# A change to a kernel

A Trainium2 kernel in raw Bass. Each change is traced through the code before it is run; then its result is given, and at the end why.

## The inputs

From the reference program:

~~~python
D_MODEL = 1024
BATCH = 1
SEQ = 256
DEPTH = 2
GRID_W = 64
CTX_LEN = 256
N_MOD = 9
NA_HEADS = 8
HEAD_DIM = 64
NA_WIDTH = NA_HEADS * HEAD_DIM
NA_KH = 8
NA_KW = 16
POOL_GROUPS = 4
POOL_CH = 128
POOL_WIDTH = POOL_GROUPS * POOL_CH
POOL_WINDOWS = (2, 4, 8, 16)
MIX_WIDTH = NA_WIDTH + POOL_WIDTH
IN_WIDTH = 3 * NA_WIDTH + POOL_WIDTH
D_FF = 2816
ROPE_THETA = 10000.0
ROPE_PAIRS = HEAD_DIM // 4
RMS_EPS = 1e-6
NEG_INF = -1e30
DEPTH_2 = 4
CHUNK = 64
N_MIXERS = 3
N_GLA = (DEPTH_2 + 2) // 3
N_MLA = (DEPTH_2 + 1) // 3
N_CONV = DEPTH_2 // 3
ALPHA = (2 * DEPTH_2) ** 0.25
BETA = (8 * DEPTH_2) ** -0.25
LN_EPS = 1e-5
PLE_DIM = 256
D_FF_2 = 4 * D_MODEL
MAX_OFFSET = 4096
GLA_HEADS = 4
GLA_DK = D_MODEL // 2 // GLA_HEADS
GLA_DV = D_MODEL // GLA_HEADS
GLA_GATE_RANK = 16
GLA_TAU = 16.0
GLA_HK = GLA_HEADS * GLA_DK
GLA_HV = GLA_HEADS * GLA_DV
GLA_SPLITS = [GLA_HK, 2 * GLA_HK, 2 * GLA_HK + GLA_HV, 2 * GLA_HK + GLA_HV + D_MODEL]
MLA_HEADS = 8
MLA_NOPE = 128
def setup_inputs(seed=0):
    out = dict(first_inputs(seed))
    for name, value in second_inputs(seed + 1).items():
        if name != "x":
            out[name + "_2"] = value
    return out
def setup_inputs(seed=0):
    import zlib
    import numpy as np
    out = dict(_drawn_inputs(seed))
    spreads = {}
    factors = {'b_mod': 3.867,
     'na_rpb': 8.0,
     'pool_scale': 3.437,
     'gla_b_gate_2': 7.887,
     'gla_norm_g_2': 8.0,
     'mla_q_norm_2': 8.0,
     'mla_kv_norm_2': 8.0}
    for name, (base, spread) in spreads.items():
        noise = np.random.default_rng([zlib.crc32(name.encode()), seed]).standard_normal(out[name].shape)
        drawn = base * np.exp(spread * noise) if base else spread * noise
        out[name] = __import__('jax').numpy.asarray(drawn.astype(out[name].dtype))
    for name, factor in factors.items():
        out[name] = (out[name] * factor).astype(out[name].dtype)
    return out
~~~

## The kernel

This version passes the check below. Parts that the changes do not touch are left out, as marked.

~~~python
from contextlib import ExitStack
import numpy as np
import concourse.bass as bass
from concourse import mybir
F32 = mybir.dt.float32
F32R = mybir.dt.float32r
I32 = mybir.dt.int32
ALU = mybir.AluOpType
ACT = mybir.ActivationFunctionType
AX = mybir.AxisListType
P = 128
D = 1024
DK = D // P
T = 256
TT = 2 * T
# ... lines 16 to 20 left out
GRID_W = 64
# ... lines 22 to 29 left out
GLA_HEADS, GLA_DK, GLA_DV, GLA_RANK, GLA_TAU = 4, 128, 256, 16, 16.0
# ... lines 31 to 34 left out
RAW, CUT = 4, 2
# ... lines 36 to 42 left out
        self.sem, self.n = sem, 0
# ... lines 44 to 51 left out
        self.rows = None
        self.lag = (0, 0)
        self.root = None
# ... lines 55 to 165 left out
def build(nc, A, out, upto=99):
    with ExitStack() as ctx:
        def sb(name, shape, dt=F32, scope=ctx):
            return scope.enter_context(nc.sbuf_tensor(name, shape, dt))
# ... lines 170 to 176 left out
        xt = sb("xt", [P, DK, TT])
# ... lines 178 to 192 left out
        picks = sb("picks", [P, 4, P])
        fac = sb("fac", [P, DK, 2])
# ... lines 195 to 197 left out
        banks = ctx.enter_context(nc.psum_tensor("bank", [P, 8, 512], F32))
        bank = [banks[:, i, :] for i in range(8)]
# ... lines 200 to 286 left out
        def walk(who, e):
# ... lines 288 to 318 left out
            def load(n, i, step, src, kt=DK, width=SC, view=None):
                if not sp:
                    return
                dst = w_raw[:, n % RAW, 0:kt, 0:width] if view is None else view(w_raw[:, n % RAW, :, :])
# ... lines 323 to 328 left out
                e.dma_start(dst, s).then_inc(landed[n % RAW], 16)
            def cut(m, i=None, step=0, halves=(0, 1)):
                if total and m >= total[0]:
                    return
                for half in halves:
# ... lines 334 to 341 left out
                    if dve:
                        e.wait_ge(S.hi_ready.sem, val(2 * m + half + 1, i, 2 * step))
                        e.tensor_tensor(lo, raw, hi.bitcast(F32), ALU.subtract).then_inc(S.lo_ready.sem, 1)
# ... lines 345 to 383 left out
            def mod_rows(i, j, per):
# ... lines 385 to 405 left out
                if dve:
# ... lines 407 to 409 left out
                    e.tensor_copy(at.rows[:, j % 2, :], b).then_inc(S.mod_rows.sem, 1)
# ... lines 411 to 504 left out
            def cut_hidden(i, p, per, n, base):
# ... lines 506 to 509 left out
                for m in range(2):
                    if dve:
                        e.wait_ge(S.hidden_hi.sem, val(base[1] + 2 * p + m + 1, i, 2 * per))
                        e.tensor_tensor(hidden_at(h_lo_f, p, m, i, per, n), tmp_y[:, m, 0:n],
                                        hidden_at(h_hi_f, p, m, i, per, n).bitcast(F32), ALU.subtract).then_inc(S.hidden_lo.sem, 1)
# ... lines 515 to 570 left out
            def to_z(n, add=False):
                def evict(i, p, per, used, b, ms):
                    for m in ms:
                        dst = part(z_f, (2 * p + m) * TT, i, 2 * per * TT, n)
                        if act and not add:
                            e.wait_ge(S.slot_used.sem, used(m))
                            e.activation(dst, b[m][:, 0:n], ACT.Copy).then_inc(S.act_evicted.sem, 1)
                        if dve and add:
                            e.wait_ge(S.slot_used.sem, used(m))
                            e.tensor_tensor(dst, dst, b[m][:, 0:n], ALU.add).then_inc(S.dve_evicted.sem, 1)
                return evict
            def copy_to(flat, width, n, scale=1.0, func=ACT.Copy):
                def evict(i, p, per, used, b, ms):
                    if act:
                        for m in ms:
                            e.wait_ge(S.slot_used.sem, used(m))
                            e.activation(part(flat, (2 * p + m) * width, i, 2 * per * width, n), b[m][:, 0:n],
                                         func, scale=scale).then_inc(S.act_evicted.sem, 1)
# ... lines 589 to 591 left out
            def token_major(w, first_col, slots, n, dst, between=None):
# ... lines 593 to 599 left out
                for s in range(slots):
# ... lines 601 to 620 left out
                    if dve:
                        e.wait_ge(S.slot_used.sem, 2 * nn + 2)
                        for t in range(tb):
                            e.tensor_copy(dst(t, s), bank[s % 2 * tb + t][:, 0:SC]).then_inc(S.dve_evicted.sem, 1)
# ... lines 625 to 628 left out
            def group_sums(dst, src, n, start, stop):
                w = n // 4
                for g in range(4):
                    mm = e.matmul(dst[32 * g:32 * g + 32, 0:w], ones[:, 0:32], src[:, g * w:g * w + w], start=start, stop=stop)
                mm.then_inc(S.pe.sem, 1)
            def spread(dst, small, n):
                w = n // 4
# ... lines 636 to 641 stand in the diff
                        if k >= 2:
                            e.wait_ge(S.pe.sem, S.pe.n if after_pairs and k % 2 == 0 else S.pe.n - 1)
                        if ready:
                            e.wait_ge(ready[0].sem, ready[1])
# ... lines 646 to 654 left out
            def pair_sum(src, k, n, square, ready):
                pair = tmp_g[:, :, 0:n]
                if square:
                    if act:
# ... lines 659 to 661 left out
                        e.activation(pair, src(slice(k, k + 2)), ACT.Square).then_inc(S.act.sem, 1)
                    S.act.n += 1
                if dve:
# ... lines 665 to 670 left out
                    x, y = (pair[:, 0, :], pair[:, 1, :]) if square else (src(k), src(k + 1))
                    e.tensor_tensor(pair[:, 0, :], x, y, ALU.add).then_inc(S.dve.sem, 1)
                S.dve.n += 1
                if pe:
                    e.wait_ge(S.dve.sem, S.dve.n)
                    group_sums(bank[6], pair[:, 0, :], n, k == 0, False)
# ... lines 677 to 680 left out
            def z_sums(n, by, square):
                base = by.n
                def sums(p):
                    if 2 * p + 2 < DK:
                        pair_sum(lambda k: z[:, k, 0:n], 2 * p, n, square, (by, base + 2 * p + 2))
                        return
# ... lines 687 to 693 stand in the diff
                    e.activation(small, bank[6][:, 0:n // 4], ACT.Sqrt, bias=stat[:, eps:eps + 1], scale=scale).then_inc(S.act.sem, 1)
                S.act.n += 1
                if dve:
                    e.wait_ge(S.act.sem, S.act.n)
                    e.reciprocal(small, small).then_inc(S.dve.sem, 1)
# ... lines 699 to 709 stand in the diff
                return [(s, slice(s * T, s * T + T)) for s in range(n // T)]
            def fetch_table(func):
                if act:
                    e.activation(stat[:, 2:3], stat[:, 8:9], func)
            def factor(layer, g_row, chunk, add, times):
                if dve:
                    g = vec("norm_g", (layer * 6 + g_row) * DK, DK).unsqueeze(2).to_broadcast([P, DK, 2])
# ... lines 717 to 723 stand in the diff
                else:
                    border()
                    column_sums(lambda k: xt[:, k, 0:n], DK, n, True)
                at.x_ready = None
                inverse_root(n, 1.0, 0, to)
            def pre_norm(layer, g_row, chunk, n, summed=False):
                if not summed:
                    pre_sums(n)
                elif act or dve:
                    e.wait_ge(S.mod_done.sem, S.mod_done.n)
                factor(layer, g_row, chunk + 1, 1.0, None)
                if dve:
                    e.wait_ge(S.dve.sem, S.dve.n)
# ... lines 737 to 749 stand in the diff
                            e.activation(a_hi[:, k, c], z[:, k, c], ACT.Identity, bias=shift[:, k, s:s + 1]).then_inc(S.act.sem, 1)
                        S.act.n += 1
                        scaled[j] = S.act.n
                    if j >= lag:
                        k, s, c = tiles[j - lag]
                        if dve:
                            e.wait_ge(S.act.sem, scaled[j - lag])
                            e.scalar_tensor_tensor(out=a_lo[:, k, c], in0=z[:, k, c], scalar=shift[:, k, s:s + 1],
                                                   in1=a_hi[:, k, c].bitcast(F32), op0=ALU.add,
                                                   op1=ALU.subtract).then_inc(S.dve.sem, 1)
# ... lines 760 to 762 left out
            def post_norm(layer, g_row, chunk, n, times):
                border()
                inverse_root(n, 1.0, 0)
                factor(layer, g_row, chunk, None, times)
                if dve:
# ... lines 768 to 778 stand in the diff
                        e.tensor_tensor(xt[:, k, c], xt[:, k, c], z[:, k, c], ALU.add).then_inc(S.dve.sem, 1)
                S.dve.n += 2 * len(tiles)
                each = n // T
                at.x_ready = [min(base + 2 * ((k + 1) * each - 1) + 3, S.dve.n) for k in range(DK)]
            def hidden_ready(tiles):
# ... lines 784 to 787 left out
            def ffn(layer, f, n, mod_a, mod_down, mod_b, mod_down_b=0):
                pre_norm(layer, 4 * f, 6 * f, n, layer == 0 and f == 0)
                parts = [(0, 16), (16, FT - 16)] if n == TT else [(0, FT)]
# ... lines 791 to 806 left out
            def attention(pairs, keys, biased, bias, scores, values, p_buf, pt_buf, out_at, finish):
# ... lines 808 to 814 left out
                def score(u):
                    return banks[:, 2 * (u % 2):2 * (u % 2) + 2, 0:span(u)]
                def turned_bank(u):
                    return banks[:, 4:6, 0:span(u)]
# ... lines 819 to 828 left out
                for t in range(U + 3):
                    if pe:
# ... lines 831 to 841 left out
                        if 0 <= t - 2 < U:
                            u = t - 2
                            pair, q = u // 2, u % 2
                            e.wait_ge(S.turned.sem, b_turn + u + 1)
                            if q == 0 and pair >= 2:
                                e.wait_ge(S.o_lo_done.sem, b_lo + pair - 1)
                            blocks = span(u) // P
                            order = [(kb, m) for kb in range(blocks) for m in range(2)] if side_by_side else [(kb, m) for m in range(2) for kb in range(blocks)]
                            for kb, m in order:
                                rows, col = out_at(q, m)
                                mm = e.matmul(bank[6 + pair % 2][rows, col:col + P], values(pair, m, kb), pt_buf[:, u % 2, m, kb * P:kb * P + P],
                                              start=kb == 0, stop=kb == blocks - 1)
                            mm.then_inc(S.mixed.sem, 1)
                    if dve:
# ... lines 856 to 873 left out
                        if t >= 3 and (t - 3) % 2:
                            pair = (t - 3) // 2
                            e.wait_ge(S.o_hi_done.sem, b_hi + pair + 1)
                            e.tensor_tensor(finish(pair, a_lo), o_view(pair, side_by_side), finish(pair, a_hi).bitcast(F32),
                                            ALU.subtract).then_inc(S.o_lo_done.sem, 1)
                    if act:
# ... lines 880 to 889 left out
                        if t >= 3 and (t - 3) % 2:
                            pair = (t - 3) // 2
                            e.wait_ge(S.mixed.sem, b_mix + t - 2)
                            e.activation(finish(pair, a_hi), o_view(pair, side_by_side), ACT.Copy).then_inc(S.o_hi_done.sem, 1)
# ... lines 894 to 905 left out
            def o_view(pair, side_by_side):
                if side_by_side:
                    return bank[6 + pair % 2][:, 0:T]
                return bank[6 + pair % 2].rearrange("p (m t) -> p m t", t=T)
            def side_load(dst, src):
                if pool:
                    e.dma_start(dst, src).then_inc(side_sem, 16)
# ... lines 913 to 915 left out
            def begin():
                if pool:
                    e.memset(ones[:, :], 1.0 / D).then_inc(S.pool.sem, 1)
                    e.memset(picks[:, :, :], 0.0).then_inc(S.pool.sem, 1)
                    e.wait_ge(S.pool.sem, 2)
                    for g in range(4):
                        e.memset(picks[32 * g:32 * g + 1, g, :], 1.0).then_inc(S.pool.sem, 1)
# ... lines 923 to 929 left out
                def table_load(dst, src):
                    if act:
                        e.dma_start(dst, src).then_inc(table_sem, 16)
# ... lines 933 to 963 left out
                if act:
                    e.wait_ge(S.dve.sem, S.dve.n)
                    e.wait_ge(S.pool.sem, S.pool.n)
                    e.activation(c_pad[:, :, 0], vec("c", 0, DK), ACT.Silu).then_inc(S.act.sem, 1)
                    e.activation(c_pad[:, :, 1], vec("c_ctx", 0, DK), ACT.Silu).then_inc(S.act.sem, 1)
# ... lines 969 to 971 left out
            def turn_x():
                if pe:
                    side_wait()
                for j, (k, s) in enumerate((k, s) for k in range(DK) for s in range(2)):
# ... lines 976 to 983 left out
                    if dve and s == 0:
                        e.wait_ge(S.pe.sem, S.pe.n)
                        e.tensor_copy(xt[:, k, 0:T], bank[j % 4][:, 0:T]).then_inc(by.sem, 1)
                    if act and s == 1:
                        e.wait_ge(S.pe.sem, S.pe.n)
                        e.activation(xt[:, k, T:TT], bank[j % 4][:, 0:T], ACT.Copy).then_inc(by.sem, 1)
# ... lines 990 to 1028 left out
            def mask_bias():
                if dve:
                    side_wait()
                    for q in range(2):
                        rows = bias[:, q, :, :].rearrange("p h (r c) -> p (h r) c", c=GRID_W)
                        e.tensor_tensor(rows, rows, Z["na_mask"][:, :].unsqueeze(1).to_broadcast([P, NA_HEADS * ROWS, GRID_W]),
# ... lines 1035 to 1037 left out
            def pool_windows(n):
# ... lines 1039 to 1046 left out
                views = [(lambda t: t[:, 0:320].rearrange("p (r c) -> p r c", r=ROWS), GRID_W, Z["pool_row"], slice(0, T), ROWS)]
                if n == TT:
                    views.append((lambda t: t[:, 320:592].rearrange("p (r c) -> p r c", r=1), T, Z["pool_ctx"], slice(T, TT), 1))
                for g, w in enumerate(POOL_WINDOWS):
                    for of, length, inv, tok, rows in views:
                        a, b = of(Z["pool_a"]), of(Z["pool_b"])
                        u = ut[:, g, tok].rearrange("p (r c) -> p r c", r=rows)
# ... lines 1054 to 1061 left out
                        step(lambda: e.tensor_tensor(b[:, :, 0:length], a[:, :, o:o + length],
                                                     inv[:, g, :].unsqueeze(1).to_broadcast([P, rows, length]), ALU.mult))
                        step(lambda: e.tensor_tensor(u, b[:, :, 0:length], u, ALU.subtract))
            def pool_products(layer, n):
                base_p, base_a, base_d = S.pe.n, S.act.n, S.dve.n
                for g in range(4):
                    b = bank[6 + g % 2][:, 0:n]
                    scale = vec("pool_scale", layer * 4 + g)
# ... lines 1070 to 1076 left out
                    if act:
                        e.wait_ge(S.pe.sem, base_p + g + 1)
                        e.activation(a_hi[:, 4 + g, 0:n], b, ACT.Copy, scale=scale).then_inc(S.act.sem, 1)
                    if dve:
                        e.wait_ge(S.act.sem, base_a + g + 1)
                        e.scalar_tensor_tensor(out=a_lo[:, 4 + g, 0:n], in0=b, scalar=scale, in1=a_hi[:, 4 + g, 0:n].bitcast(F32),
                                               op0=ALU.mult, op1=ALU.subtract).then_inc(S.dve.sem, 1)
# ... lines 1084 to 1086 left out
            def mix(layer, last):
                n = T if last else TT
                pre_norm(layer, 2, 3, TT)
# ... lines 1090 to 1105 left out
                gemm(w, [(0, DK)], 2, 2, a_op(n), copy_to(qk_f, TT, n, HEAD_DIM ** -0.5), S.act_evicted)
                gemm(w, [(0, DK)], 2, 2, a_op(TT), copy_to(qk_f[:, 4 * TT:], TT, TT), S.act_evicted, first_col=NA_WIDTH)
                qk_done = S.act_evicted.n
                gemm(w, [(0, DK)], 2, 2, a_op(n), copy_to(ut[:].rearrange("p a t -> p (a t)"), TT, n), S.act_evicted,
# ... lines 1110 to 1113 left out
                token_major(w, 2 * NA_WIDTH, 2, TT, lambda t, s: v_na[:, t, s * SC:(s + 1) * SC], mask_bias())
# ... lines 1115 to 1118 left out
                def head_rows(m):
                    return slice(m * HEAD_DIM, (m + 1) * HEAD_DIM)
                def na_out(q, m):
                    return head_rows(m), q * P
                def na_values(first):
                    return lambda pair, m, kb: v_na[:, first + kb, (2 * pair + m) * HEAD_DIM:(2 * pair + m + 1) * HEAD_DIM]
                attention(NA_HEADS // 2, (TT, TT), (T, T), lambda pair, q: bias[:, q, 2 * pair:2 * pair + 2, :],
                          lambda pair, m, q: [(qk[head_rows(m), pair, q * P:q * P + P], qk[head_rows(m), 4 + pair, :])],
                          na_values(0), prob, probT, na_out, lambda pair, buf: buf[:, pair, 0:T])
                if not last:
                    if not pool:
                        border(but=S.pool)
                    attention(NA_HEADS // 2, (T, T), None, None,
                              lambda pair, m, q: [(qk[head_rows(m), pair, T + q * P:T + q * P + P], qk[head_rows(m), 4 + pair, T:TT])],
                              na_values(2), prob, probT, na_out, lambda pair, buf: buf[:, pair, T:TT])
# ... lines 1134 to 1148 left out
            def cut_x():
                done = {}
                for k in range(DK):
                    if act:
# ... lines 1153 to 1155 left out
                        e.activation(a_hi[:, k, 0:T], xt[:, k, 0:T], ACT.Copy).then_inc(S.act.sem, 1)
                    S.act.n += 1
                    if dve:
                        e.wait_ge(S.act.sem, S.act.n)
                        e.tensor_tensor(a_lo[:, k, 0:T], xt[:, k, 0:T], a_hi[:, k, 0:T].bitcast(F32), ALU.subtract).then_inc(S.dve.sem, 1)
# ... lines 1161 to 1163 left out
            def product_norm(w, kgs, rhs, row):
# ... lines 1165 to 1170 left out
                    e.wait_ge(S.dve_evicted.sem, last[1] - lag[1])
                wm = matrix(w) if sp else None
                tile = lambda t: z[:, t, 0:T]
                pair_sum = lambda p: tmp_y[:, p % 2, 0:T]
# ... lines 1175 to 1181 stand in the diff
                def evict(t, b, used):
                    if dve:
                        e.wait_ge(S.slot_used.sem, used)
                        if t < 6:
                            e.scalar_tensor_tensor(out=tile(t), in0=xt[:, t, 0:T], scalar=ALPHA, in1=b[:, 0:T], op0=ALU.mult,
# ... lines 1187 to 1201 left out
                def shift_pair(p):
                    if dve:
# ... lines 1204 to 1206 left out
                        for t in (2 * p, 2 * p + 1):
                            if p < 3:
                                e.tensor_tensor(tile(t), tile(t), centre, ALU.subtract).then_inc(S.dve.sem, 1)
                            else:
                                e.scalar_tensor_tensor(out=tile(t), in0=xt[:, t, 0:T], scalar=ALPHA, in1=centre, op0=ALU.mult,
                                                       op1=ALU.subtract).then_inc(S.dve.sem, 1)
# ... lines 1213 to 1236 left out
                def total_of(dst, src, by, count, start=False, stop=False):
                    if pe:
                        e.wait_ge(by.sem, count)
                        if dst is centre_sum:
                            e.matmul(dst, ones[:, :], src, start=start, stop=stop).then_inc(S.pe.sem, 1)
                        else:
                            group_sums(dst, src, T, start, stop)
# ... lines 1244 to 1279 left out
                for p in range(4):
                    b = bank[2 * (p % 2):2 * (p % 2) + 2]
                    for g, (k0, kt) in enumerate(kgs):
# ... lines 1283 to 1301 left out
                        if p == 1 and g == 0:
                            if act:
                                e.wait_ge(S.pe.sem, S.pe.n)
                                e.activation(centre, centre_sum, ACT.Copy, scale=4.0).then_inc(S.act.sem, 1)
# ... lines 1306 to 1336 left out
                total_of(power, tmp_g[:, 1, T:TT], S.act, squared[4], stop=True)
                if act:
                    e.wait_ge(S.pe.sem, of_mean)
                    e.activation(mean_s, mean[:, 0:quarter], ACT.Copy).then_inc(S.act.sem, 1)
                S.act.n += 1
# ... lines 1342 to 1353 stand in the diff
                    e.wait_ge(S.act.sem, S.act.n)
                    e.tensor_tensor(mean_2, mean_s, mean_s, ALU.mult).then_inc(S.dve.sem, 1)
                    e.wait_ge(S.pe.sem, far_done - 1)
                    e.wait_ge(S.dve.sem, S.dve.n + 1)
                    e.tensor_tensor(small, power[:, 0:quarter], mean_2, ALU.subtract).then_inc(S.dve.sem, 1)
                S.dve.n += 2
                if act:
                    e.wait_ge(S.dve.sem, S.dve.n)
                    e.activation(small, small, ACT.Sqrt, bias=stat[:, 1:2]).then_inc(S.act.sem, 1)
                S.act.n += 1
                if dve:
                    e.wait_ge(S.act.sem, S.act.n)
                    e.reciprocal(small, small).then_inc(S.dve.sem, 1)
# ... lines 1367 to 1373 stand in the diff
                if dve:
                    e.wait_ge(S.pe.sem, far_done)
                    e.wait_ge(S.dve_evicted.sem, base + 8)
                centre_tile(0)
                centre_tile(1)
                if dve:
                    e.wait_ge(S.pe.sem, rooted)
                for k in range(DK + 1):
# ... lines 1382 to 1389 stand in the diff
                            e.activation(a_hi[:, k, 0:T], tile(k), ACT.Identity, bias=vec("ln_b_2", row + k)).then_inc(S.act.sem, 1)
                            e.activation(xt[:, k, 0:T], tile(k), ACT.Identity, bias=vec("ln_b_2", row + k)).then_inc(S.act.sem, 1)
                        S.act.n += 2
                        scaled[k] = S.act.n - 1
                    if k:
                        m = k - 1
                        if dve:
                            e.wait_ge(S.act.sem, scaled[m])
                            e.scalar_tensor_tensor(out=a_lo[:, m, 0:T], in0=tile(m), scalar=vec("ln_b_2", row + m),
                                                   in1=a_hi[:, m, 0:T].bitcast(F32), op0=ALU.add, op1=ALU.subtract).then_inc(S.dve.sem, 1)
# ... lines 1400 to 1430 left out
            def wide_slot(src, kt, width, tiles, go_on=True, later=None):
# ... lines 1432 to 1434 left out
                if pe:
                    e.wait_ge(S.lo_ready.sem, 2 * n + 2)
                    hi, lo = view(cut_slot(w_hi, n)), view(cut_slot(w_lo, n))
                    for j, (dst, ops) in enumerate(tiles):
                        if later and j == later[0]:
                            later[1]()
                        for k in range(kt):
                            mm = three(dst, *ops(hi, lo, k), k == 0, k == kt - 1)
# ... lines 1443 to 1448 left out
            p_in, p_hi, p_lo, pj = xt[:, 0:2, T:TT], a_hi[:, 0:2, T:TT], a_lo[:, 0:2, T:TT], xt[:, :, T:TT]
# ... lines 1450 to 1454 left out
            def ple_turn():
                base_p = S.pe.n
                for k in range(2):
# ... lines 1458 to 1470 left out
                    if dve:
                        e.wait_ge(S.act.sem, S.act.n)
                        e.tensor_tensor(p_lo[:, k, :], b, p_hi[:, k, :].bitcast(F32), ALU.subtract).then_inc(S.dve.sem, 1)
# ... lines 1474 to 1493 left out
            def ple(i):
# ... lines 1495 to 1497 left out
                def gated(i, p, per, used, b, ms):
                    for m in ms:
# ... lines 1500 to 1503 left out
                        if dve:
# ... lines 1505 to 1508 left out
                            e.tensor_tensor(xt[:, t, 0:T], xt[:, t, 0:T], tmp_y[:, m, 0:T], ALU.add).then_inc(S.dve.sem, 1)
# ... lines 1510 to 1517 left out
            def a_from(src, made, used):
                base_a, base_d = S.act.n, S.dve.n
                for k in range(DK):
# ... lines 1521 to 1525 left out
                    if dve:
                        e.wait_ge(S.act.sem, base_a + k + 1)
                        e.tensor_tensor(a_lo[:, k, 0:T], src(k), a_hi[:, k, 0:T].bitcast(F32), ALU.subtract).then_inc(S.dve.sem, 1)
# ... lines 1529 to 1538 left out
            def gla(j, i):
# ... lines 1540 to 1550 left out
                def decays():
# ... lines 1552 to 1571 left out
                    if act:
                        e.wait_ge(S.pe.sem, S.pe.n)
                        for h in range(GLA_HEADS):
                            e.activation(e_l[:, h, :], bank[4 + h % 2][:, (h // 2) * T:(h // 2) * T + T], ACT.Identity,
                                         bias=vec("gla_b_gate_2", j * GLA_HEADS + h)).then_inc(S.act.sem, 1)
# ... lines 1577 to 1719 left out
                quarter = T // 4
# ... lines 1721 to 1741 left out
                small = r_tmp[:, 0:GLA_HEADS * quarter]
                if act:
                    e.wait_ge(S.pe.sem, S.pe.n)
                    e.activation(small, bank[6][:, 0:GLA_HEADS * quarter], ACT.Sqrt, bias=stat[:, 0:1], scale=D / GLA_DV).then_inc(S.act.sem, 1)
                S.act.n += 1
                if dve:
                    e.wait_ge(S.act.sem, S.act.n)
                    e.reciprocal(small, small).then_inc(S.dve.sem, 1)
# ... lines 1750 to 1762 left out
                for t in range(DK + 2):
# ... lines 1764 to 1774 left out
                    if t >= 2:
                        m = t - 2
                        if dve:
                            e.wait_ge(S.act.sem, scaled[m])
                            e.tensor_tensor(a_lo[:, m, 0:T], qg_kg(m), a_hi[:, m, 0:T].bitcast(F32), ALU.subtract).then_inc(S.dve.sem, 1)
# ... lines 1780 to 1808 left out
            def mla(j, i):
# ... lines 1810 to 1818 left out
                c_out, quarter = S.act_evicted.n, T // 4
                small = [r_tmp[:, c * quarter:(c + 1) * quarter] for c in range(2)]
                root = [bank[7][:, 0:T], bank[5][:, 0:T]]
# ... lines 1822 to 1840 left out
                def invert(c):
                    if act:
                        e.wait_ge(S.pe.sem, summed[c])
                        e.activation(small[c], bank[6][:, 0:quarter], ACT.Sqrt, bias=stat[:, 0:1], scale=D / 256).then_inc(S.act.sem, 1)
                    S.act.n += 1
                    if dve:
                        e.wait_ge(S.act.sem, S.act.n)
                        e.reciprocal(small[c], small[c]).then_inc(S.dve.sem, 1)
# ... lines 1849 to 1856 left out
                def scale(c, name):
                    made = []
                    for t in range(3):
# ... lines 1860 to 1871 left out
                        if t:
                            k = 2 * c + t - 1
                            if dve:
                                e.wait_ge(S.act.sem, made[t - 1])
                                e.tensor_tensor(a_lo[:, k, 0:T], c_in[:, k, :], a_hi[:, k, 0:T].bitcast(F32), ALU.subtract).then_inc(S.dve.sem, 1)
# ... lines 1877 to 1905 left out
                scale(1, "mla_kv_norm_2")
# ... lines 1907 to 1918 left out
                low = slice(64, 128)
                bc = lambda t: t[low, :].unsqueeze(1).to_broadcast([64, 4, T])
                def turned(dst, src, other, cos, sin):
                    for out_, x, y, op in ((dst, src, cos, ALU.mult), (other, other, sin, ALU.mult), (dst, dst, other, ALU.add)):
                        step(lambda: e.tensor_tensor(out_, x, y, op))
                read = []
                for half in range(2):
# ... lines 1926 to 1935 left out
                    for x in range(2):
                        hs, b = slice(4 * half + 2 * x, 4 * half + 2 * x + 2), slice(b0 + 2 * x, b0 + 2 * x + 2)
                        if act:
                            e.wait_ge(S.slot_used.sem, 2 * at.slot)
                            e.activation(qn[:, hs, :], banks[:, b, 0:T], ACT.Copy, scale=MLA_SCALE).then_inc(S.act.sem, 1)
                            e.activation(qr[64:128, hs, :], banks[64:128, b, T:TT], ACT.Copy, scale=MLA_SCALE).then_inc(S.act.sem, 1)
                            e.activation(qs[64:96, hs, :], banks[96:128, b, T:TT], ACT.Copy, scale=MLA_SCALE).then_inc(S.act.sem, 1)
                        S.act.n += 3
                        if dve:
                            e.wait_ge(S.act.sem, S.act.n)
                            e.tensor_scalar(qs[96:128, hs, :], banks[64:96, b, T:TT], MLA_SCALE, None, ALU.mult).then_inc(S.dve.sem, 1)
# ... lines 1947 to 1957 left out
                for half in range(2):
# ... lines 1959 to 1970 left out
                    hs = slice(4 * half, 4 * half + 4)
# ... lines 1972 to 1987 left out
                attention(MLA_HEADS // 2, keys, keys, lambda pair, q: mask_m[:, q, 0:keys[q]].unsqueeze(1).to_broadcast([P, 2, keys[q]]),
                          lambda pair, m, q: [(qn[:, 2 * pair + m, q * P:q * P + P], kn[:, 2 * pair + m, 0:keys[q]]),
                                              (qr[low, 2 * pair + m, q * P:q * P + P], kr[low, 0, 0:keys[q]])],
                          lambda pair, m, kb: v_m[:, kb, (2 * pair + m) * MLA_V:(2 * pair + m + 1) * MLA_V],
                          prob_m, probT_m, lambda q, m: (slice(0, P), m * T + q * P), lambda pair, buf: buf[:, 2 * pair:2 * pair + 2, 0:T])
# ... lines 1993 to 1997 left out
            def conv(j, i):
# ... lines 1999 to 2016 left out
                def taps():
                    for k in range(DK):
                        for tap in range(3):
                            x, f = cu[:, k, tap:tap + T], vec("conv_w_2", tap * DK + k)
# ... lines 2021 to 2038 left out
            def finish():
                border()
                base_p, base_d = S.pe.n, S.dve.n
                for j, (b, k4) in enumerate((b, k4) for b in range(2) for k4 in range(2)):
                    if pe:
                        for k in range(4):
                            mm = e.transpose(bank[j][:, k * P:k * P + P], xt[:, k4 * 4 + k, b * P:b * P + P], eye[:, :])
# ... lines 2046 to 2055 left out
                    e.wait_ge(S.stored.sem, 32)
            def shift_by(columns):
                if not total:
                    shift_from.append((at.slot, columns))
            def network():
# ... lines 2061 to 2067 stand in the diff
                if pool or act or dve:
                    side_wait()
                cut(0)
                cut(1)
                yield
                for layer in range(DEPTH):
                    last = layer == DEPTH - 1
                    yield ffn(layer, 0, TT, 2 * (not last), 2 * (not last), 2 * last, 1 * (not last))
                    yield mix(layer, last)
                    if not last:
                        yield ffn(layer, 1, TT, 2, 2, 2)
# ... lines 2079 to 2110 left out
INPUTS = (
# ... lines 2112 to 2114 left out
    "conv_w_in_2", "conv_w_2", "conv_w_out_2", "ln_g_2", "ln_b_2", "mlp_w1_2", "mlp_w2_2", "ple_w_gate_2", "ple_w_proj_2",
# ... lines 2116 to 2129 left out
~~~

## The check

Each version is built for the chip and then run in the instruction-level simulator with its race detector on. The run must end, and the outputs must be finite and agree with the reference within bounds. A version can fail by a data race, a semaphore race, a deadlock, NaN or inf, wrong values, a read of memory that it has not written, or a refusal by the build. The simulator fills memory that was never written with NaN and refuses most reads of bytes that still belong to an earlier tile.

## Change 1, to the kernel above

~~~diff
--- before.py
+++ after.py
@@ -636,6 +636,17 @@
                 for g in range(4):
                     mm = e.matmul(dst[:, g * w:g * w + w], picks[:, g, :], small[:, 0:w], start=True, stop=True)
                 mm.then_inc(S.pe.sem, 1)
+            def spread_halves(pair, small, n):
+                w = n // 4
+                for g in (0, 2, 1, 3):
+                    rows = slice(64 * (g // 2), 64 * (g // 2) + 64)
+                    mm = e.matmul(bank[pair[g // 2]][:, (g % 2) * w:(g % 2) * w + w], picks[rows, g, :], small[rows, 0:w],
+                                  start=True, stop=True)
+                mm.then_inc(S.pe.sem, 1)
+            def halves_of(x):
+                return x.rearrange("p (h t) -> p h t", h=2)
+            def in_halves(pair):
+                return banks[:, pair[0]:pair[1] + 1:pair[1] - pair[0], 0:T // 2]
             def column_sum(src, k, tiles, n, square, ready=None, after_pairs=False):
                 if square:
                     if act:
@@ -687,7 +698,8 @@
                     for m in range(2):
                         column_sum(lambda k: z[:, k, 0:n], 2 * p + m, DK, n, square, (by, base + 2 * p + m + 1), True)
                 return sums
-            def inverse_root(n, scale, eps, to=7):
+            def inverse_root(n, scale, eps, to=None):
+                to = to or ((5, 7) if n == TT else (4, 5))
                 small = r_tmp[:, 0:n // 4]
                 if act:
                     e.wait_ge(S.pe.sem, S.pe.n)
@@ -699,11 +711,11 @@
                 S.dve.n += 1
                 if pe:
                     e.wait_ge(S.dve.sem, S.dve.n)
-                    spread(bank[to], small, n)
+                    spread_halves(to, small, n)
                 S.pe.n += 1
                 if dve:
                     e.wait_ge(S.pe.sem, S.pe.n)
-                at.root = bank[to]
+                at.root = (lambda c: bank[to[c.start // T]][:, 0:T]) if n == TT else (lambda c: in_halves(to))
             def vec(name, row, n=1):
                 return cols[:, COL[name] + row:COL[name] + row + n]
             def streams(n):
@@ -717,7 +729,7 @@
                     e.scalar_tensor_tensor(out=fac[:, :, :], in0=mod_vec(layer, chunk), scalar=add if add else times,
                                            in1=g, op0=ALU.add if add else ALU.mult, op1=ALU.mult).then_inc(S.dve.sem, 1)
                 S.dve.n += 1
-            def pre_sums(n, to=7):
+            def pre_sums(n, to=None):
                 if at.x_ready:
                     for k in range(DK):
                         column_sum(lambda k: xt[:, k, 0:n], k, DK, n, True, (S.dve, at.x_ready[k]))
@@ -737,13 +749,14 @@
                 shift = mod_vec(layer, chunk)
                 tiles = [(k, s, c) for k in range(DK) for s, c in streams(n)]
                 lag = len(tiles) // DK + 1
+                whole = (lambda x: x) if n == TT else halves_of
                 scaled, done = {}, {}
                 for j in range(len(tiles) + lag):
                     if j < len(tiles):
                         k, s, c = tiles[j]
                         if dve:
-                            e.scalar_tensor_tensor(out=z[:, k, c], in0=xt[:, k, c], scalar=fac[:, k, s:s + 1],
-                                                   in1=at.root[:, c], op0=ALU.mult, op1=ALU.mult).then_inc(S.dve.sem, 1)
+                            e.scalar_tensor_tensor(out=whole(z[:, k, c]), in0=whole(xt[:, k, c]), scalar=fac[:, k, s:s + 1],
+                                                   in1=at.root(c), op0=ALU.mult, op1=ALU.mult).then_inc(S.dve.sem, 1)
                         S.dve.n += 1
                         if act:
                             e.wait_ge(S.dve.sem, S.dve.n)
@@ -768,11 +781,12 @@
                     e.wait_ge(S.dve.sem, S.dve.n)
                 tiles = [(k, s, c) for k in range(DK) for s, c in streams(n)]
                 base = S.dve.n
+                whole = (lambda x: x) if n == TT else halves_of
                 for j in range(len(tiles) + 1):
                     if dve and j < len(tiles):
                         k, s, c = tiles[j]
-                        e.scalar_tensor_tensor(out=z[:, k, c], in0=z[:, k, c], scalar=fac[:, k, s:s + 1],
-                                               in1=at.root[:, c], op0=ALU.mult, op1=ALU.mult).then_inc(S.dve.sem, 1)
+                        e.scalar_tensor_tensor(out=whole(z[:, k, c]), in0=whole(z[:, k, c]), scalar=fac[:, k, s:s + 1],
+                                               in1=at.root(c), op0=ALU.mult, op1=ALU.mult).then_inc(S.dve.sem, 1)
                     if dve and j:
                         k, s, c = tiles[j - 1]
                         e.wait_ge(S.dve.sem, base + max(2 * j - 2, 1))
@@ -1175,7 +1189,7 @@
                 pair_squares = lambda p: tmp_g[:, p % 2, :].rearrange("p (m t) -> p m t", t=T)
                 squares_sum = lambda p: r_tmp[:, T:TT] if p == 1 else tmp_g[:, 0, 0:T]
                 centre, centre_sum, mean, power = tmp_y[:, 0, T:TT], bank[5][:, 0:T], bank[6], bank[7]
-                far, root, quarter = bank[5][:, 0:T], bank[4][:, 0:T], T // 4
+                far, root, quarter = (5, 6), (4, 7), T // 4
                 mean_s, mean_2, small = (tmp_y[:, 1, T:T + quarter], tmp_y[:, 1, T + quarter:T + 2 * quarter], r_tmp[:, 0:quarter])
                 summed, shifted, squared, powered = {}, {}, {}, {}
                 said = Counts(a=0, d=0)
@@ -1342,12 +1356,12 @@
                 if pe:
                     e.wait_ge(S.act.sem, S.act.n)
                     e.wait_ge(S.dve.sem, shifted[3])
-                    spread(far, mean_s, T)
+                    spread_halves(far, mean_s, T)
                 S.pe.n += 1
                 far_done = S.pe.n
                 def centre_tile(k):
                     if dve:
-                        e.tensor_tensor(tile(k), tile(k), far, ALU.subtract).then_inc(S.dve.sem, 1)
+                        e.tensor_tensor(halves_of(tile(k)), halves_of(tile(k)), in_halves(far), ALU.subtract).then_inc(S.dve.sem, 1)
                     S.dve.n += 1
                     centred[k] = S.dve.n
                 if dve:
@@ -1367,7 +1381,7 @@
                 S.dve.n += 1
                 if pe:
                     e.wait_ge(S.dve.sem, S.dve.n)
-                    spread(root, small, T)
+                    spread_halves(root, small, T)
                 S.pe.n += 1
                 rooted = S.pe.n
                 centred, scaled, done = {}, {}, {}
@@ -1382,8 +1396,8 @@
                     if k < DK:
                         if dve:
                             e.wait_ge(S.dve.sem, centred[k])
-                            e.scalar_tensor_tensor(out=tile(k), in0=tile(k), scalar=vec("ln_g_2", row + k), in1=root,
-                                                   op0=ALU.mult, op1=ALU.mult).then_inc(S.dve.sem, 1)
+                            e.scalar_tensor_tensor(out=halves_of(tile(k)), in0=halves_of(tile(k)), scalar=vec("ln_g_2", row + k),
+                                                   in1=in_halves(root), op0=ALU.mult, op1=ALU.mult).then_inc(S.dve.sem, 1)
                         S.dve.n += 1
                         if act:
                             e.wait_ge(S.dve.sem, S.dve.n)
@@ -2061,7 +2075,7 @@
                 yield begin()
                 turn_x()
                 pad_bias()
-                pre_sums(TT, 6)
+                pre_sums(TT, (3, 6))
                 mods(1, 4)
                 mods(1, 4)
                 at.rows = rows_mod
~~~

### Trace

1. The hunks in order.
- New `spread_halves`: four matmuls in order g = 0, 2, 1, 3, each with 64 contraction rows, into `bank[pair[0]]` and `bank[pair[1]]`, with one increment of `S.pe.sem`. New views `halves_of` and `in_halves`.
- `inverse_root`: the default target goes from bank 7 to (5, 7) for n = TT and (4, 5) for n = T. `at.root` becomes a function.
- `pre_sums`: only the default changes.
- `pre_norm` and `post_norm`: the operand is `at.root(c)`, with `whole` around the output and `in0`.
- `product_norm`: `far` goes from bank 5 to (5, 6) and `root` from bank 4 to (4, 7). Two spreads and two DVE reads follow.
- `network`: `pre_sums(TT, 6)` becomes `pre_sums(TT, (3, 6))`.

2. Do the half contractions pick the right rows? `begin` zeroes `picks` and then sets `picks[32 * g:32 * g + 1, g, :]` to 1. The ones sit at rows 0, 32, 64 and 96. For g = 0 and 1, `rows` is 0:64, which holds rows 0 and 32. For g = 2 and 3 it is 64:128, which holds rows 64 and 96. Each product copies row 32g of `small` to all 128 partitions, the same value as before. Both operands start at partition 0 or 64, which are legal row tile starts. `small` is written on all 128 partitions, since the Sqrt reads all partitions of bank 6 and `group_sums` covers 32g to 32g+32 for four values of g.

3. Columns for n = TT: w = 128. g = 0 fills columns 0:128 of `pair[0]`, and g = 1 fills 128:256. These are tokens 0 to 255. g = 2 and 3 do the same in `pair[1]` for tokens 256 to 511. The reader uses `bank[to[c.start // T]][:, 0:T]`; slices start at 0 or 256, so the index is 0 or 1. This agrees.

4. Columns for n = T: w = 64. `pair[0]` columns 0:128 hold tokens 0 to 127, and `pair[1]` columns 0:128 hold tokens 128 to 255. `in_halves` gives `banks[:, 4:6:1, 0:128]` for (4, 5), `5:7:1` for (5, 6) and `4:8:3`, banks 4 and 7, for (4, 7). Each has shape [128, 2, 128]. `halves_of` splits 256 columns as h = 2, t = 128, so halves match tokens. The partition step is one row, with later steps inside the partition. Each DVE instruction takes one tensor from PSUM and one from SBUF, and the output is in SBUF. That meets the one-PSUM-input rule.

5. Can the two row tiles collide? The Trainium skill's PSUM page forbids writes from different row tiles into one bank at the same time. Rows 0:64 always go to `pair[0]` and rows 64:128 to `pair[1]`, and every pair has distinct members. g = 0 and g = 1 share a bank but also share a row tile. `start=True` for g = 1 clears bits but not g = 0's data, and nothing accumulates there.

6. Is a single increment on g = 3 enough, with g = 1 on the other row tile just before it? The skill's TensorE page says matmuls start and complete in program order even across tiles, and calls one increment on the last tile sound. The count stays one per spread, so every `S.pe.n += 1` still matches.

7. `inverse_root` with a pair that contains bank 6, in `network`. ACT reads `bank[6][:, 0:n // 4]` and increments. DVE waits for that and takes the reciprocal. PE waits `S.dve.n` before the spread. The overwrite of bank 6 is ordered after the read.

8. Bank 3 in `network`. `turn_x` used `bank[j % 4]`, and its readers are ACT and DVE. With no `x_ready`, `pre_sums` first calls `border()`; the DVE and ACT steps after it also wait in a chain. The root in bank 3 must then survive two `mods(1, 4)` calls and the first `pre_norm`. The body of `mods` and the bank of `mod_rows` are left out, so this cannot be closed from the page.

9. Could the first gemm overwrite bank 3 while `pre_norm` still reads it? `cut(0)` and `cut(1)` precede the first ffn, which points to slot 0 as its first weight slot. The printed loops for slots use `bank[s % 2 * tb + t]` and `bank[2 * (p % 2):...]`, so a first slot of two tiles would fall in banks 0 and 1. Banks 2 and 3 follow only after all eight k of that slot. Tile k = 7 of `a_lo` comes on DVE after the last `z` scale, which is the last root read. The gemm body itself is left out, but this order keeps bank 3 safe.

10. Banks 5 and 7 in the other TT norms. `post_norm` begins with `border()`. In `pre_norm` without a border, PE waits `S.dve.n` before the spread, and `at.x_ready` ends at the final DVE count of `post_norm`, so the old reads of the same banks are over. In `mix`, `token_major` with four token tiles reaches bank 5, but it follows gemms that need every `a_lo` tile. `attention` uses 4 and 5 for turned blocks, later still. `z_sums` and `pair_sum` write only bank 6.

11. `product_norm`, far in (5, 6). Bank 6 is `mean`. ACT waits `of_mean` and copies `mean[:, 0:quarter]` to `mean_s`; then PE waits `S.act.n` before the spread. The only visible read of bank 6 is over. Bank 5 is `centre_sum`; ACT copied it to `centre` in pair 1, and the wait on `shifted[3]` follows. At the same time DVE may read `power`, bank 7, having waited only `far_done - 1`. PE then writes banks 5 and 6, so there is no collision, and `far_done - 1` is still the final `power` product.

12. Root in (4, 7). PE waits `S.dve.n` after `reciprocal`. The chain is subtract from `power`, Sqrt, reciprocal, so the bank 7 read is complete. Meanwhile `centre_tile(0)` and `centre_tile(1)` read 5 and 6 while PE writes 4 and 7, which are disjoint. DVE then waits `rooted` before the first scale. If the two spreads had shared a bank this would be a collision; the pairs do not.

13. After `product_norm`, DVE still reads 5, 6, 4 and 7 while later PE work may start. Lines 1400 to 1430 and the openings of `gla`, `mla`, `conv` and the MLP are left out. The visible uses come after full products: `decays` reads banks 4 and 5, the `mla` roots are in 7 and 5, and sums are in 6. A first product that needs all eight a tiles lets later banks be reached only after the last root read. An early tile in bank 6 or 7 would race, but no printed line shows one.

14. Same-engine DVE order: `z` and `xt` are written and read with the former waits. The lagged add waits `base + max(2 * j - 2, 1)` as before, and the instruction counts are unchanged. The in-place views have identical input and output order.

15. Weighing. No fault appears in values, shapes, counts or operand rules. The riskiest new access is the spread into bank 6 while `mean` lived there, and it is closed by `e.wait_ge(S.act.sem, S.act.n)` before `spread_halves(far, mean_s, T)`. The open risk is a PSUM race on bank 3 during `mods`, or on 6 and 7 after a norm, and both rest on left-out lines. The forecast is a pass, with a data race as the alternative.

Verdict before the run: it passes the check (chance of passing: 73 in 100).

### Result

The version passed the check. It also gave the right result on a Trainium2 chip.

## Why change 1 passed

A near version failed with a data race:

~~~text
PsumBankConflict: PSUM bank conflict (core 0): PE WRITE(bank) and the earlier PE WRITE(bank) both use PSUM bank 6, partitions 0-31, and nothing orders them: the earlier instruction is PE instruction #69 and engine PE is only synchronized with PE instructions through #68. PSUM collision: two Tensor Engine matmuls from different row tiles (stationary operands at SBUF partitions 0 and 32, tiling mode 32x128) write the same PSUM bank quadrant (partitions 0-127 and 0-127) without ordering. The PE array runs different row tiles of one tiling mode concurrently; on trn2 this is NRT error 1004 (PSUM_COLLISION) at 4 or more fp32 columns per matmul and silently wrong sums at 1-2 columns.
[cut]
~~~

From that version to this one (the hunks that bear on the fault; 8 others are left out):

~~~diff
--- before.py
+++ after.py
@@ -635,7 +635,17 @@
                 w = n // 4
                 for g in range(4):
-                    rows = slice(32 * g, 32 * g + 32)
-                    mm = e.matmul(dst[:, g * w:g * w + w], picks[rows, g, :], small[rows, 0:w], start=True, stop=True)
+                    mm = e.matmul(dst[:, g * w:g * w + w], picks[:, g, :], small[:, 0:w], start=True, stop=True)
                 mm.then_inc(S.pe.sem, 1)
+            def spread_halves(pair, small, n):
+                w = n // 4
+                for g in (0, 2, 1, 3):
+                    rows = slice(64 * (g // 2), 64 * (g // 2) + 64)
+                    mm = e.matmul(bank[pair[g // 2]][:, (g % 2) * w:(g % 2) * w + w], picks[rows, g, :], small[rows, 0:w],
+                                  start=True, stop=True)
+                mm.then_inc(S.pe.sem, 1)
+            def halves_of(x):
+                return x.rearrange("p (h t) -> p h t", h=2)
+            def in_halves(pair):
+                return banks[:, pair[0]:pair[1] + 1:pair[1] - pair[0], 0:T // 2]
             def column_sum(src, k, tiles, n, square, ready=None, after_pairs=False):
                 if square:
@@ -689,5 +699,6 @@
                         column_sum(lambda k: z[:, k, 0:n], 2 * p + m, DK, n, square, (by, base + 2 * p + m + 1), True)
                 return sums
-            def inverse_root(n, scale, eps, to=7):
+            def inverse_root(n, scale, eps, to=None):
+                to = to or ((5, 7) if n == TT else (4, 5))
                 small = r_tmp[:, 0:n // 4]
                 if act:
@@ -701,9 +712,9 @@
                 if pe:
                     e.wait_ge(S.dve.sem, S.dve.n)
-                    spread(bank[to], small, n)
+                    spread_halves(to, small, n)
                 S.pe.n += 1
                 if dve:
                     e.wait_ge(S.pe.sem, S.pe.n)
-                at.root = bank[to]
+                at.root = (lambda c: bank[to[c.start // T]][:, 0:T]) if n == TT else (lambda c: in_halves(to))
             def vec(name, row, n=1):
                 return cols[:, COL[name] + row:COL[name] + row + n]
@@ -2063,5 +2076,5 @@
                 turn_x()
                 pad_bias()
-                pre_sums(TT, 6)
+                pre_sums(TT, (3, 6))
                 mods(1, 4)
                 mods(1, 4)
~~~

The easiest break is inside the spread, where several row tiles write PSUM. The Trainium skill's PSUM page forbids different row tiles from writing one bank at the same time. In `spread_halves`, `rows = slice(64 * (g // 2), ...)` and `bank[pair[g // 2]]` use the same index. Partitions 0 to 63 (g = 0, 1) always write `pair[0]`, and 64 to 127 (g = 2, 3) always write `pair[1]`. Every pair printed in the hunks listed has two different banks: (5, 7), (4, 5) and (3, 6).

The near version had `rows = slice(32 * g, 32 * g + 32)` with all four products going to one `dst`. Its message names stationary operands at partitions 0 and 32, mode 32x128, and PSUM bank 6. These are the g = 0 and g = 1 products, likely of the spread called through `pre_sums(TT, 6)`. Disjoint columns did not help, because the conflict is per bank quadrant, and nothing ordered the second write after PE #69. Rule and message agree.

The plain `spread`, before and after this change, contracts all 128 rows, so there is one row tile and no such pair. `picks[:, g, :]` has ones only at row 32g, which lies in the half that g uses, so each product still selects exactly one row. The chip run gave the right result.

The trace in hindsight. The forecast was right. Step 5 decided it: it tied each row half to its own bank, and every pair has distinct members. Step 6 soundly kept the single increment on the last product. Steps 8, 9, 10 and 13 rested partly on left-out lines: the bodies of `mods` and gemm, and what follows `product_norm`. Step 9 guessed the banks of the first gemm. The pass of the race detector settles those doubts for the checker, so the possible races on banks 3, 6 and 7 named in step 15 were not reported. Step 15 ranked the reuse of bank 6 after `mean` as the riskiest access, though the near run shows the row-tile pairing was the sharper one.

To carry over. When a matmul is split along the contraction rows so that its parts can run as separate row tiles, check that parts on different row tiles never write the same PSUM bank, even in disjoint columns, unless something orders them.
